# A change to a kernel

A Trainium2 kernel in raw Bass. Each change is traced through the code before it is run; then its result is given, and at the end why.

## The inputs

From the reference program:

~~~python
D_MODEL = 1024
BATCH = 1
SEQ = 2048
DEPTH = 1
DEC_BATCH = 8
DEC_SEQ = 1
PAST_LEN = 8192
PAGE_SIZE = 128
HEAD_DIM = 128
MIX_WIDTH = D_MODEL
GDN_HEADS = (MIX_WIDTH // 2) // HEAD_DIM
GDN_DK = HEAD_DIM
GDN_DV = HEAD_DIM
GDN_CONV = 4
GDN_CHUNK = 64
GDN_QK = GDN_HEADS * GDN_DK
GDN_V = GDN_HEADS * GDN_DV
GDN_CONV_CH = 2 * GDN_QK + GDN_V
DSA_HEADS = (MIX_WIDTH - GDN_V) // HEAD_DIM
DSA_KV_HEADS = 2
DSA_GROUP = DSA_HEADS // DSA_KV_HEADS
DSA_Q = DSA_HEADS * HEAD_DIM
DSA_KV = DSA_KV_HEADS * HEAD_DIM
IDX_HEADS = 8
IDX_DIM = 64
INDEX_W_SCALE = (IDX_HEADS * IDX_DIM) ** -0.5
TOPK_MAX = 256
Q_BLOCK = 128
NUM_BUCKETS = 32
MAX_DISTANCE = 128
D_FF = 2816
FFN_CONV = 3
EPS = 1e-6
_SPLIT_SIZES = (GDN_CONV_CH, GDN_V, GDN_HEADS, GDN_HEADS, DSA_Q, DSA_KV, DSA_KV, IDX_HEADS * IDX_DIM, IDX_DIM, IDX_HEADS)
D_IN = sum(_SPLIT_SIZES)
SPLIT_POINTS = tuple(int(p) for p in np.cumsum(_SPLIT_SIZES)[:-1])
kernel_name = 'hybrid_gdn_dsa_convffn_step'
~~~

The reference program's inputs, by name, type and shape:

~~~text
x_prompt: float32 [1, 2048, 1024]
x_sample: float32 [8, 1, 1024]
cache_k: float32 [1, 640, 128, 2, 128]
cache_v: float32 [1, 640, 128, 2, 128]
cache_idx_k: float32 [1, 640, 128, 64]
state_gdn: float32 [1, 8, 4, 128, 128]
state_gdn_conv: float32 [1, 8, 3, 1536]
state_ffn_conv: float32 [1, 8, 2, 5632]
page_table: int32 [8, 64]
rel_bias: float32 [32, 4]
norm_mix: float32 [1, 1024]
w_in: float32 [1, 1024, 3664]
gdn_conv_w: float32 [1, 4, 1536]
gdn_a_log: float32 [1, 4]
gdn_dt_bias: float32 [1, 4]
gdn_out_norm: float32 [1, 128]
q_norm: float32 [1, 128]
k_norm: float32 [1, 128]
w_out: float32 [1, 1024, 1024]
norm_ffn: float32 [1, 1024]
w_up: float32 [1, 1024, 5632]
ffn_conv_w: float32 [1, 3, 5632]
ffn_conv_b: float32 [1, 5632]
w_down: float32 [1, 2816, 1024]
~~~

## The kernel

This version passes the check below. Parts that the changes do not touch are left out, as marked.

~~~python
from contextlib import ExitStack, contextmanager
import itertools
import math
import numpy as np
import concourse.bass as bass
from concourse import mybir
F32 = mybir.dt.float32
F32R = mybir.dt.float32r
BF16 = mybir.dt.bfloat16
I32 = mybir.dt.int32
U32 = mybir.dt.uint32
ALU = mybir.AluOpType
# ... lines 13 to 15 left out
P = 128
SEQ, DEC, D = 2048, 8, 1024
KD = D // P
NT = SEQ // P
# ... lines 20 to 22 left out
HD = 128
GH = 4
QH, KVH = 4, 2
# ... lines 26 to 42 left out
NSEL = 256
PAST, PAGE = 8192, 128
NPAGE = PAST // PAGE
# ... lines 46 to 52 left out
BUCKETS = 32
def bucket_starts():
    n = np.arange(1, 256)
    half = BUCKETS // 2
# ... lines 57 to 61 left out
    def __init__(self, eng, sem):
        self.eng, self.sem, self.n, self.base, self.per = eng, sem, 0, 0, None
        self.total = 0
# ... lines 65 to 70 left out
        self.base, self.n, self.per, self.count = self.start + i * per, 0, per, count
    def leave(self):
        assert self.n == self.per, f"{self.n} steps in a turn, not {self.per}"
        self.total = self.base = self.start + self.per * self.count
        self.total, self.n = self.start + self.per * self.count, 0
        self.base = self.total
class Ctx:
    def __init__(self, nc, stack, name):
        self.nc, self.stack, self.name, self.all = nc, stack, name, []
    def sb(self, name, shape, dt=F32):
        return self.stack.enter_context(self.nc.sbuf_tensor(f"{self.name}_{name}", shape, dt))
    def ps(self, name, shape, dt=F32):
        return self.stack.enter_context(self.nc.psum_tensor(f"{self.name}_p_{name}", shape, dt))
    def sem(self, name):
        s = self.stack.enter_context(self.nc.semaphore(f"{self.name}_{name}"))
        self.all.append(s)
        return s
# ... lines 88 to 141 left out
        last = dve.tensor_scalar(K.near[:, h, :], ge, diff[:, 0, h:h + 1], None, ALU.mult)
# ... lines 143 to 167 left out
        s_w, s_gain, s_sum, s_mean, s_root, s_inv, s_norm, s_turn, s_ht, s_mm, s_out, s_span, s_step = (
            c.sem(n) for n in "w gain sum mean root inv norm turn ht mm out span step".split())
# ... lines 170 to 337 left out
def channels(nc, K, w_in, conv_w, conv_state, outs):
# ... lines 339 to 344 left out
    PER = 3 + 2
# ... lines 346 to 356 left out
    with phase(nc, "chan") as (c, stack):
# ... lines 358 to 364 left out
        rows = c.sb("rows", [DEC * 3, CONV_CH])
# ... lines 366 to 371 stand in the diff
        s_w, s_st = K.s_w_chan, c.sems("st")
        s_flat = c.sems("flat", BANKS)
        held = [acc[0][:, i * KD * P:(i + 1) * KD * P].rearrange("p (k n) -> p k n", k=KD) for i in range(2)]
# ... lines 375 to 380 left out
        def _(sp):
# ... lines 382 to 387 left out
            for i in range(2):
                sp.dma_start(held[i], wv[:, :, C_IQ + (2 + i) * P:C_IQ + (3 + i) * P]).then_inc(s_held[i], 16)
            sp.dma_start(rows[:, :], conv_state).then_inc(s_past, 16)
# ... lines 391 to 396 stand in the diff
                keep = min(cols.stop, SEQ) - cols.start
# ... lines 398 to 404 left out
            sp.dma_start(K.d_iq[:, :, SEQ:TOK].rearrange("m p r -> p m r"), iqs[:, :, :]).then_inc(s_state, 16)
# ... lines 406 to 517 left out
        def _(dve):
# ... lines 519 to 536 left out
            for u in range(FROM):
                g, m = divmod(u, IQS)
                cols, at = plain(g), m * WIDTH
                keep = min(cols.stop, SEQ) - cols.start
# ... lines 541 to 546 left out
            dve.wait_ge(s_kept, 1)
# ... lines 548 to 553 stand in the diff
                        if idx == 0:
# ... lines 555 to 559 left out
class Events(dict):
    def __init__(self, c):
        super().__init__()
        self.c = c
# ... lines 564 to 566 left out
PAIRS = DEC // 2
SIDE = 16
QUARTERS = 4
def mix(nc, K, x_prompt, x_sample, w_out, norm_ffn, w_up, up_conv_w, up_conv_b):
    with phase(nc, "mix") as (c, stack):
        two = lambda name, shape, dt=F32: [c.sb(f"{name}{b}", shape, dt) for b in range(2)]
# ... lines 573 to 734 left out
def ffn_up(nc, K, w_up, w_down, conv_state, outs):
    PAST = DEC * 2
# ... lines 737 to 740 left out
        two = lambda name, shape, dt=F32: [c.sb(f"{name}{b}", shape, dt) for b in range(2)]
# ... lines 742 to 750 left out
        S = {n: c.sem(n) for n in ("parth partl zero tturn taps mm free hist step silu res").split()}
# ... lines 752 to 891 left out
            step = Steps(dve, S["step"])
# ... lines 893 to 923 left out
        PER = NT + 1
# ... lines 925 to 942 left out
        def tiles(o, g):
            first = o * PER + g * TG + (g > 1)
            return range(first, o * PER + (g + 1) * TG + (g > 0))
# ... lines 946 to 1089 left out
class Select:
    RING = 3
    def __init__(self, c, K, pairs, stored, count):
        self.c, self.K, self.pairs, self.stored, self.count_for = c, K, list(pairs), stored, count
        two = lambda name, shape, dt=F32: [c.sb(f"{name}{b}", shape, dt) for b in range(2)]
# ... lines 1095 to 1101 stand in the diff
        self.trial, self.other, self.miss = (c.sb(n, [P, 2], I32) for n in ("trial", "other", "miss"))
        self.flip, self.sgn = c.sb("flip", [P, 1], I32), c.sb("sgn", [P, 1], I32)
        self.count, self.signs, self.normal = c.sb("count", [P, 2]), c.sb("signs", [P, 1]), c.sb("normal", [P, 1])
        self.p_sc = [c.ps(f"sc{i}", [P, 512]) for i in range(2)]
        self.S = {n: c.sem(f"sel_{n}") for n in "score relu sum own tried signs step left".split()}
        self.s_iq, self.s_out = c.sems("sel_iq"), c.sem("sel_out")
    def tiles(self):
        return [(p, b, 2 * p + b) for p in self.pairs for b in range(2)]
# ... lines 1110 to 1112 left out
        return sum(len(self.units(u)) for _, _, u in self.tiles() if u < t)
# ... lines 1114 to 1117 left out
    w_step = staticmethod(lambda p: 1.0 + 2.3 * (2 * p + 1) / 16)
# ... lines 1119 to 1125 stand in the diff
        for s_stored in self.stored:
            sp.wait_ge(s_stored, self.count_for(t))
        for half in range(2):
            sp.dma_start(self.iq[t % 2][half * ID:(half + 1) * ID, :, :, :].bitcast(F32).rearrange("d a h n -> d (a h) n"),
                         self.K.d_iq2[:, :, :, t * P:(t + 1) * P].rearrange("a h d n -> d (a h) n")).then_inc(self.s_iq[t % 2], 16)
    def sync(self, sp):
        S = self.S
        for b in range(2):
            self.fetch(sp, 2 * self.pairs[0] + b)
        for p in self.pairs:
            for b in range(2):
                for _, kc in self.units(2 * p + b):
# ... lines 1138 to 1143 stand in the diff
                t = 2 * p + b
                yield self.w_mask(t)
# ... lines 1146 to 1152 stand in the diff
            for b in range(2):
                t = 2 * p + b
                pe.wait_ge(self.s_iq[b], 32 * (p - self.pairs[0] + 1))
                for u, (h, kc) in enumerate(self.units(t)):
# ... lines 1157 to 1159 left out
                        pe.wait_ge(S["relu"], n - 1)
# ... lines 1161 to 1166 stand in the diff
                yield self.w_mask(2 * p + b)
    def scalar(self, act):
        S = self.S
        for p in self.pairs:
            for b in range(2):
                t = 2 * p + b
                for u, (h, kc) in enumerate(self.units(t)):
                    n, cols = self.first(t) + u, self.cols(t, kc)
                    width = cols.stop - cols.start
                    act.wait_ge(S["score"], n + 1)
                    if n >= self.RING:
# ... lines 1178 to 1183 stand in the diff
                act.activation(self.signed[:, 0:nk], self.sc[1][:, 0:nk], ACT.Sign, scale=-1.0,
                               bias=self.trial[:, 1:2].bitcast(F32), accum_out=self.signs[:, :]).then_inc(S["signs"], 1)
# ... lines 1186 to 1188 left out
    def vector(self, dve):
        K, S = self.K, self.S
        trial, other, miss, count, signs = self.trial, self.other, self.miss, self.count, self.signs
        step = Chain(dve, S["step"])
        step(dve.tensor_scalar(self.iw[:, :, :], K.small[:, :, 2 * GH + ID:], INDEX_SCALE, None, ALU.mult))
        for p in self.pairs:
            for b in range(2):
# ... lines 1196 to 1200 left out
                for u, (h, kc) in enumerate(self.units(t)):
# ... lines 1202 to 1205 left out
                    if h == 0:
                        dve.tensor_scalar(s[:, cols], r, w, None, ALU.mult).then_inc(S["sum"], 1)
                    else:
                        dve.wait_ge(S["sum"], n - chunks + 1)
                        dve.scalar_tensor_tensor(out=s[:, cols], in0=r, scalar=w, in1=s[:, cols], op0=ALU.mult, op1=ALU.add)\
                           .then_inc(S["sum"], 1)
                    if u + 1 == len(self.units(t)):
                        own = s[:, t * P:(t + 1) * P]
                        dve.wait_ge(S["sum"], n + 1)
                        dve.tensor_tensor(own, own, K.below[:, 384:512], ALU.min).then_inc(S["own"], 1)
# ... lines 1216 to 1221 stand in the diff
                dve.wait_ge(S["tried"], q * 33 + m + 1)
                bit = 31 - m
                last = dve.tensor_scalar(self.tie[:, 0:na], self.sc[0][:, 0:na], trial[:, 0:1].bitcast(F32), None, ALU.is_ge, ALU.add,
                                         accum_out=count[:, 0:1])
# ... lines 1226 to 1231 left out
                dve.wait_ge(S["signs"], q * 32 + m + 1)
# ... lines 1233 to 1235 left out
                    dve.tensor_scalar(trial[:, :], trial[:, :], 1 << 30, None, ALU.bitwise_xor).then_inc(S["tried"], 1)
# ... lines 1237 to 1241 left out
            for b in range(2):
                t = 2 * p + b
                nk = (t + 1) * P
                s, level, tie, order = self.sc[b][:, 0:nk], trial[:, b:b + 1].bitcast(F32), self.tie[:, 0:nk], self.order[:, 0:nk]
# ... lines 1246 to 1262 left out
                if self.nth(t):
                    dve.wait_ge(self.s_out, 16 * self.nth(t))
# ... lines 1265 to 1270 stand in the diff
    def until(self, share):
        while self.at < share * self.total:
            step = next(self.stream, None)
            if step is None:
                return
            self.at += step
    def spend(self, w):
        self.spent += w
        self.until(self.spent / self.first)
    def rest(self):
        for _ in self.stream:
            pass
class Attention:
    RING, LAG, DEEP = 3, 2, 3
    W_S, W_T, W_E = 1.2, 1.2, 1.6
    def __init__(self, c, K, tiles):
        self.c, self.K, self.tiles = c, K, tiles
        self.NS = len(tiles) * QH
        most = (max(tiles) + 1) * P
        two = lambda name, shape, dt=F32: [c.sb(f"a_{name}{b}", shape, dt) for b in range(2)]
        self.kt, self.v, self.s_kv = K.a_kt, K.a_v, K.s_kv
        self.qin, self.qg = two("qin", [P, QH, P]), two("qg", [P, QH, P])
        self.left = two("left", [P, most], BF16)
        self.tri, self.shut = c.sb("a_tri", [P, P], BF16), c.sb("a_shut", [P, P], BF16)
        self.lg = [c.sb(f"a_lg{i}", [P, most]) for i in range(self.DEEP)]
        self.pt = [c.sb(f"a_pt{i}", [P, 4, P]) for i in range(self.RING)]
        self.ob, self.ot = two("ob", [P, QH, HD]), two("ot", [P, QH, P])
        self.gain = c.sb("a_gain", [P, 1])
        self.sq = c.sb("a_sq", [P, QH, P])
        self.rq = c.sb("a_rq", [P, self.NS])
        self.bias, self.sums, self.inv = (c.sb(f"a_{n}", [P, self.NS]) for n in ("bias", "sums", "inv"))
        self.p_l = [c.ps(f"a_l{i}", [P, 512]) for i in range(2)]
        self.p_t, self.p_o = c.ps("a_t", [P, 4, P]), c.ps("a_o", [P, 512])
        self.S = {n: c.sem(f"a_{n}") for n in ("gain sq mean root scale consts qg lg evac max exp turn copied pv took step").split()}
        self.s_q, self.s_left, self.s_st = c.sems("a_q"), c.sems("a_left"), c.sems("a_st")
# ... lines 1306 to 1321 left out
        return sum(self.groups(m) for m in range(n))
    def turns(self, s):
        return self.units(min(max(s - self.LAG, 0), self.NS)) + sum(self.extra(u) for u in range(s)) + 1
    def total(self):
        return self.units(self.NS) * (self.W_S + self.W_T) + (self.NS + self.LAG + 1) * self.W_E
# ... lines 1327 to 1329 left out
        K, S = self.K, self.S
# ... lines 1331 to 1367 left out
    def finished(self, sp):
        for b in range(2):
            sp.wait_ge(self.s_st[b], len(self.tiles) // 2 * 16)
    def tensor(self, pe):
        K, S = self.K, self.S
# ... lines 1373 to 1446 left out
        K, S = self.K, self.S
# ... lines 1448 to 1513 left out
        dve.tensor_scalar(part, part, SCALE, None, ALU.mult).then_inc(self.S["scale"], 1)
    def vector(self, dve):
        K, S = self.K, self.S
        step = Chain(dve, S["step"])
# ... lines 1518 to 1549 left out
        S = self.S
# ... lines 1551 to 1569 left out
class Delta:
# ... lines 1571 to 1574 left out
    def __init__(self, c, K, out_gain, state_out):
        self.c, self.K, self.out_gain, self.state_out = c, K, out_gain, state_out
        two = lambda name, shape: [c.sb(f"{name}{b}", shape) for b in range(2)]
        HW = self.HW
        self.raw, self.z = K.rule_raw, two("z", HW)
        self.kwd, self.kn, self.vb = two("kwd", [P, 2 * GH, P]), two("kn", HW), two("vb", HW)
        self.er, self.et, self.el = two("er", HW), two("et", HW), two("el", HW)
        self.at, self.atm, self.x, self.xt = two("at", HW), two("atm", HW), two("x", HW), two("xt", HW)
        self.y = [two(f"y{i}", HW) for i in range(2)]
        self.st = c.sb("st", [P, 2, 24])
        self.gain = c.sb("gain", [P, 1])
        self.A, self.B = ([c.ps(f"{n}{b}", HW) for b in range(2)] for n in "AB")
        self.S = {n: c.sem(n) for n in ("gain zero gb sq ss sums root row er dif dec eup qd turnk kn kwd turnv vb back kh gram sys syst at "
                                        "first blank mask yv ycopy prod upd wt wtc vnew vnc kv kvo state osq mean oroot on outt res step").split()}
        self.s_raw, self.s_z, self.s_st = K.s_raw, c.sems("ldz"), c.sems("st")
        self.steps = 0
    def total(self, pairs):
        early = self.W_SUMS + self.W_ROWS + self.W_TURN_K + self.W_TURN_V + self.W_BACK + self.W_GRAM + self.W_SYS
        late = self.W_WT + self.W_VNEW + self.W_KVO + self.W_NORM + self.W_OUT
        return 2 * len(pairs) * (early + (LEVELS - 1) * (self.W_YV + self.W_PROD) + late)
# ... lines 1595 to 1606 left out
        S, N = self.S, self.N
# ... lines 1608 to 1641 left out
    def tensor(self, pe, side, pairs):
        K, S, A, B = self.K, self.S, self.A, self.B
# ... lines 1644 to 1761 left out
        S, A, B, st = self.S, self.A, self.B, self.st
# ... lines 1763 to 1829 left out
        K, S = self.K, self.S
# ... lines 1831 to 1884 left out
        K, S, A, B, st = self.K, self.S, self.A, self.B, self.st
        step = Chain(dve, S["step"], self.steps)
# ... lines 1887 to 1996 left out
    def __init__(self, c, K, a_log, dt_bias, p_cum, p_all):
        self.c, self.K, self.a_log, self.dt_bias = c, K, a_log, dt_bias
        self.x, self.pos, self.e = (c.sb(f"g_{n}", [P, TILES, GH]) for n in ("x", "pos", "e"))
        self.bias = c.sb("g_bias", [P, 2, GH])
        self.rowi, self.coli, self.both, self.shifted = (c.sb(f"g_{n}", [P, P], I32) for n in ("rowi", "coli", "both", "shifted"))
        self.p_cum, self.p_all = p_cum, p_all
        self.S = {n: c.sem(f"g_{n}") for n in "load step abs exp one ln g cum cum_exp iota sig alog diff freed ready".split()}
    flat = staticmethod(lambda t: t[:, :, :].rearrange("p t h -> p (t h)"))
    def sync(self, sp):
        sp.dma_start(self.bias[:, 0, :], self.dt_bias.broadcast_to([P, GH])).then_inc(self.S["load"], 16)
        sp.dma_start(self.bias[:, 1, :], self.a_log.broadcast_to([P, GH])).then_inc(self.S["load"], 16)
# ... lines 2008 to 2011 left out
        K, S, flat, x, pos, e, bias = self.K, self.S, self.flat, self.x, self.pos, self.e, self.bias
        step = Chain(dve, S["step"])
# ... lines 2014 to 2039 left out
        K = self.K
# ... lines 2041 to 2046 left out
    def scalar(self, act):
        K, S, flat = self.K, self.S, self.flat
        act.wait_ge(S["load"], 32)
        act.activation(self.bias[:, 1, :], self.bias[:, 1, :], ACT.Exp).then_inc(S["alog"], 1)
        act.activation(K.beta[:, :, :], K.small[:, :, GH:2 * GH], ACT.Exp, scale=-1.0).then_inc(S["sig"], 1)
        act.wait_ge(S["abs"], 1)
        act.activation(self.e[:, :, :], self.x[:, :, :], ACT.Exp).then_inc(S["exp"], 1)
        act.wait_ge(S["one"], 1)
        act.activation(self.e[:, :, :], self.e[:, :, :], ACT.Ln).then_inc(S["ln"], 1)
        act.wait_ge(S["diff"], 1)
        act.activation(flat(K.bexp), flat(K.decay_sum), ACT.Exp).then_inc(S["cum_exp"], 1)
        act.activation(flat(K.glast), flat(K.glast), ACT.Exp).then_inc(S["cum_exp"], 1)
        act.activation(K.kdec[:, :, :], K.kdec[:, :, :], ACT.Exp).then_inc(S["cum_exp"], 1)
    def tensor(self, pe):
        K, S, flat = self.K, self.S, self.flat
# ... lines 2062 to 2065 left out
class Chain:
    def __init__(self, eng, sem, n=0):
        self.eng, self.sem, self.n = eng, sem, n
    def __call__(self, ins):
        self.n += 1
        ins.then_inc(self.sem, 1)
        self.eng.wait_ge(self.sem, self.n)
# ... lines 2073 to 2078 stand in the diff
    VALS = 4
    NC = DEC * QH
    BLOCKS = QUARTERS * PAIRS
    W_PREP, W_SCORE, W_RULE, W_SEARCH, W_SLOT, W_ATTEND = 3.0, 2.6, 2.0, 2.4, 5.0, 2.4
# ... lines 2083 to 2089 stand in the diff
        self.wrow = c.sb("wrow", [P, DEC, IH])
# ... lines 2091 to 2094 left out
        self.row, self.nhit, self.count, self.need, self.tierow, self.newtie = (
            small(n) for n in "row nhit count need tierow newtie".split())
        self.trial, self.other, self.miss = (small(n, I32) for n in "trial other miss".split())
# ... lines 2098 to 2101 left out
        self.side, self.nextkey, self.page = c.sb("side", [P, SIDE]), c.sb("nextkey", [P, PAGE]), c.sb("page", [P, 1])
# ... lines 2103 to 2108 left out
        with ExitStack() as part:
            self.slot_tiles(Ctx(c.nc, part, c.name))
# ... lines 2111 to 2122 stand in the diff
        R = self.R
        self.tie, self.order = c.sb("tie", [P, PAIRS, PAGE]), c.sb("order", [P, PAIRS, PAGE])
# ... lines 2125 to 2131 left out
    def slot_tiles(self, c):
# ... lines 2133 to 2139 left out
        self.left = [c.sb(f"left{b}", [P, self.HALF, 2, SIDE], BF16) for b in range(2)]
        self.right = [c.sb(f"right{b}", [P, self.HALF, self.VALS, SIDE], BF16) for b in range(2)]
        self.boxes = c.sb("boxes", [2 * SIDE, self.VALS, PAIRS, SIDE])
        self.own = c.sb("own", [P, SIDE])
        self.picked = c.sb("picked", [P, QUARTERS, self.VALS * PAIRS, SIDE])
# ... lines 2145 to 2151 stand in the diff
        self.nprod, self.ln, self.top, self.mx, self.tot, self.share = (c.sb(n, four) for n in "nprod ln top mx tot share".split())
# ... lines 2153 to 2155 left out
        self.bias = c.sb("bias", [P, self.BLOCKS, QH])
# ... lines 2157 to 2161 left out
    def total(self):
        return (2 * self.W_PREP + (self.UNITS + 2) * self.W_SCORE + self.RULE_STEPS * self.W_RULE + (self.ROUNDS + 2) * self.W_SEARCH
                + self.SLOT_STEPS * self.W_SLOT + self.ATTEND_STEPS * self.W_ATTEND)
    flat = staticmethod(lambda t: t[:, :, :].rearrange("p a b -> p (a b)"))
    flat4 = staticmethod(lambda t: t[:, :, :, :].rearrange("p q i h -> p (q i h)"))
    pair = staticmethod(lambda t: t[:, :, :, :].rearrange("p q i h -> p q (i h)"))
# ... lines 2168 to 2176 stand in the diff
                             K.d_iq[:, hp * ID:(hp + 1) * ID, SEQ:TOK].rearrange("m d b -> d m b")).then_inc(S["iq"], 16)
        for _ in range(2):
            yield self.W_PREP
        sp.dma_start(self.raw[:, :, :], K.d_qkv[:, :, SEQ:TOK].rearrange("m p r -> p m r")).then_inc(S["load"], 16)
        sp.dma_start(self.z[:, :, :], K.d_z[:, :, SEQ:TOK].rearrange("m p r -> p m r")).then_inc(S["load"], 16)
        sp.dma_start(self.out_gain[:, :], self.ins["gdn_out_norm"].rearrange("l (p o) -> (l p) o", o=1)).then_inc(S["load"], 16)
        sp.dma_start(self.q[:, :, :], K.d_q[:, :, SEQ:TOK].rearrange("m p r -> p m r")).then_inc(S["q"], 16)
        sp.dma_start(self.q_gain[:, :], K.q_gain).then_inc(S["q"], 16)
        for _ in range(self.UNITS + 2):
# ... lines 2186 to 2190 left out
        for _ in range(self.RULE_STEPS):
# ... lines 2192 to 2199 left out
        for _ in range(self.ROUNDS + 2):
            yield self.W_SEARCH
        for _ in range(self.SLOT_STEPS):
            yield self.W_SLOT
        for _ in range(self.ATTEND_STEPS):
            yield self.W_ATTEND
        sp.wait_ge(S["out"], 1)
        sp.dma_start(K.d_mix[GH:, :, SEQ:TOK].rearrange("m p r -> p m r"), self.out[:, :, :]).then_inc(S["outst"], 16)
    def finished(self, sp):
# ... lines 2209 to 2219 stand in the diff
        K, S = self.K, self.S
# ... lines 2221 to 2231 left out
        pool.affine_select(out=v, in_=v, compare_op=ALU.is_ge, fill=0.0, base=SIDE - 1, pattern=[[-1, QUARTERS * P]],
                           channel_multiplier=SIDE).then_inc(S["spread"], 1)
# ... lines 2234 to 2241 stand in the diff
            yield self.W_RULE
        for _ in range(self.ROUNDS + 2):
            yield self.W_SEARCH
        for _ in range(self.SLOT_STEPS):
            yield self.W_SLOT
# ... lines 2247 to 2255 stand in the diff
                yield self.W_ATTEND
        for _ in range(self.ATTEND_STEPS - 2 * QUARTERS):
# ... lines 2258 to 2265 left out
    def scalar(self, act):
        for _ in range(2):
            yield self.W_PREP
        yield from self.score_scalar(act)
        yield from self.rule_scalar(act)
        for _ in range(self.ROUNDS + 2):
            yield self.W_SEARCH
        for _ in range(self.SLOT_STEPS):
            yield self.W_SLOT
        yield from self.attend_scalar(act)
    def vector(self, dve):
        step = Chain(dve, self.S["step"])
        yield from self.prepare_vector(dve, step)
        yield from self.score_vector(dve)
        yield from self.rule_vector(dve, step)
        yield from self.search_vector(dve, step)
        yield from self.slot_vector(dve, step)
        yield from self.attend_vector(dve, step)
    def prepare_tensor(self, pe):
        K, S, bank = self.K, self.S, self.bank
# ... lines 2286 to 2291 left out
    def prepare_vector(self, dve, step):
        K, S, bank = self.K, self.S, self.bank
        iqs, bd, wd, wrow, rel, snew = self.iqs, self.bd, self.wd, self.wrow, self.rel, self.snew
# ... lines 2295 to 2316 left out
        dve.wait_ge(S["wread"], 1)
# ... lines 2318 to 2320 left out
        two = snew[:, :].rearrange("p (i q) -> p i q", q=2)
# ... lines 2322 to 2324 left out
    def score_tensor(self, pe):
        K, S, bank = self.K, self.S, self.bank
# ... lines 2327 to 2339 stand in the diff
                if u == 0:
                    pe.wait_ge(S["bd"], 1)
                    pe.wait_ge(S["wread"], 1)
                pe.wait_ge(S["copy"], u + 1)
                if u >= 2:
                    pe.wait_ge(S["mul"], u - 1)
# ... lines 2346 to 2348 left out
                last.then_inc(S["score"], 1)
            yield self.W_SCORE
    def score_scalar(self, act):
        S = self.S
# ... lines 2353 to 2360 left out
        S = self.S
        for step in range(self.UNITS + 2):
# ... lines 2363 to 2374 left out
                dve.tensor_reduce(self.s[:, u // self.PER, at:at + 8], self.part[u % 2][:, :, :], AX.X, ALU.add).then_inc(S["sum"], 1)
# ... lines 2376 to 2379 left out
        K, S, bank, R = self.K, self.S, self.bank, self.R
# ... lines 2381 to 2415 left out
        yield self.W_RULE
# ... lines 2417 to 2422 stand in the diff
        act.activation(self.eg[:, :], self.bank[0][:, 0:R], ACT.Exp).then_inc(S["eg"], 1)
# ... lines 2424 to 2426 left out
        for _ in range(8):
# ... lines 2428 to 2430 left out
        for _ in range(self.RULE_STEPS - 10):
            yield self.W_RULE
    def rule_vector(self, dve, step):
        K, S, bank, R = self.K, self.S, self.bank, self.R
# ... lines 2435 to 2450 left out
        step(dve.scalar_tensor_tensor(out=self.qn[:, :], in0=heads_of(0), scalar=HD ** -0.5, in1=flat(sq)[:, 0:R], op0=ALU.mult, op1=ALU.mult))
# ... lines 2452 to 2454 left out
        for _ in range(1 + self.READS):
# ... lines 2456 to 2728 left out
    def attend_vector(self, dve, step):
# ... lines 2730 to 2802 left out
        for h in range(QH):
# ... lines 2804 to 2813 stand in the diff
    with phase(nc, "keys_of") as (c_kv, stack_kv):
        K.a_kt, K.a_v = c_kv.sb("kt", [P, KVH, SEQ]), c_kv.sb("v", [P, NT, KVH * HD])
        K.s_kv = c_kv.sems("kv", 4)
        K.rule_raw = [c_kv.sb(f"raw{b}", [P, 3 * GH, P]) for b in range(2)]
        K.s_raw, K.s_open = c_kv.sems("raw"), c_kv.sem("open")
        with phase(nc, "step") as (c, stack):
            few = TILES * GH
# ... lines 2821 to 2833 stand in the diff
            def _(pe):
                gate.tensor(pe)
                alongside(att.tensor(pe), beside(sample.tensor(pe)))
# ... lines 2837 to 2843 stand in the diff
                sample.begin(pool)
                alongside(att.gpsimd(pool), beside(sample.gpsimd(pool)))
            @block.vector
# ... lines 2847 to 2853 stand in the diff
            att2 = Attention(c, K, LATE)
            pairs = range(NT // 2)
# ... lines 2856 to 2883 left out
def build(nc, ins, outs):
    K = Held()
    def scratch(name, shape, dt=F32):
        return nc.dram_tensor(f"scratch_{name}", shape, dt, kind="Internal").ap()
# ... lines 2888 to 2896 left out
    with ExitStack() as held:
        def keep(name, shape, dt=F32, stack=held):
            return stack.enter_context(nc.sbuf_tensor(name, shape, dt))
        K.ident, K.ones = keep("ident", [P, P]), keep("ones", [P, P])
        K.s_page = [held.enter_context(nc.semaphore(f"page{b}")) for b in range(2)]
        K.s_k, K.s_v = (held.enter_context(nc.semaphore(n)) for n in ("gathered_k", "gathered_v"))
        K.s_w_chan = [held.enter_context(nc.semaphore(f"w_chan{b}")) for b in range(2)]
        K.s_first_m, K.s_first_w = (held.enter_context(nc.semaphore(n)) for n in ("first_m", "first_w"))
        right = held.enter_context(ExitStack())
        K.on_right = lambda name, shape: right.enter_context(nc.sbuf_tensor(name, shape, F32, side="right"))
        K.w_mix = ins["w_out"].rearrange("l k n -> (l k) n")
        with ExitStack() as mixer:
            K.upto, K.before, K.after = (keep(name, [P, P], F32, mixer) for name in ("upto", "before", "after"))
            K.below = keep("below", [P, 896], F32, mixer)
# ... lines 2911 to 2916 stand in the diff
            with ExitStack() as hidden:
                K.ht = keep("ht", [P, KD, COLS], F32, hidden)
# ... lines 2919 to 2921 left out
                with ExitStack() as early:
                    K.k, K.v = (keep(name, [P, TILES, KVH * HD], F32, early) for name in ("k", "v"))
# ... lines 2924 to 2929 stand in the diff
                per_token = lambda name: keep(name, [P, TILES, GH], F32, rule)
# ... lines 2931 to 2976 left out
def kernel(**inputs):
# ... lines 2978 to 2985 left out
    for name, shape in _OUTS:
        outs[name] = nc.dram_tensor(f"out_{name}", shape, F32, kind="ExternalOutput").ap().rearrange(_FLAT[name])
# ... lines 2988 to 2990 left out
~~~

## The check

Each version is built for the chip and then run in the instruction-level simulator with its race detector on. The run must end, and the outputs must be finite and agree with the reference within bounds. A version can fail by a data race, a semaphore race, a deadlock, NaN or inf, wrong values, a read of memory that it has not written, or a refusal by the build. The simulator fills memory that was never written with NaN and refuses most reads of bytes that still belong to an earlier tile.

## Change 1, to the kernel above

~~~diff
--- before.py
+++ after.py
@@ -366,6 +366,7 @@
         p_g = [c.ps(f"g{b}", [P, 512]) for b in range(BANKS)]
         p_x = c.ps("x", [P, 512])
         s_taps, s_zero, s_step, s_state, s_past = (c.sem(n) for n in ("taps", "zero", "step", "state", "past"))
+        s_pid, s_half = c.sem("pid"), c.sem("half")
         s_held, s_iqst = c.sems("held"), c.sems("iqst", IQS)
         s_mm, s_high, s_lo, s_evac, s_hist, s_conv, s_silu = (c.sem(n) for n in ("mm", "high", "lo", "evac", "hist", "conv", "silu"))
         s_old, s_kept, s_tail = (c.sem(n) for n in ("old", "kept", "tail"))
@@ -391,6 +392,8 @@
             for i in range(4):
                 sp.dma_start(taps[:, i, :], conv_w[i, :].rearrange("(m p) -> p m", p=P), allow_slow_non_contiguous=True)\
                   .then_inc(s_taps, 16)
+            for req in range(2):
+                sp.dma_start(K.pid[req * NPAGE:(req + 1) * NPAGE, :], K.page_table[req], allow_slow_non_contiguous=True).then_inc(s_pid, 16)
             for u in range(FROM):
                 g, m = divmod(u, IQS)
                 cols, at = plain(g), m * WIDTH
@@ -548,6 +551,10 @@
             for b in range(2):
                 dve.memset(pre[b][:, 0:3], 0.0).then_inc(s_zero, 1)
             dve.wait_ge(s_taps, 64)
+            dve.wait_ge(s_pid, 32)
+            dve.tensor_scalar(K.page_half[:, :, 0], K.pid[:, :], 1, None, ALU.logical_shift_left).then_inc(s_half, 1)
+            dve.tensor_scalar(K.page_half[:, :, 1], K.pid[:, :], 1, 1, ALU.logical_shift_left, ALU.bitwise_or).then_inc(s_half, 1)
+            dve.wait_ge(s_half, 2)
             for n in range(IQS, CHUNKS):
                 for idx in range(NG):
                     if idx < 4 and n > IQS and kind(n - 1)[0] == "conv":
@@ -1095,7 +1102,8 @@
         self.iq = two("iq", [P, 2, IH, P], F32R)
         self.iw = c.sb("iw", [P, TILES, IH])
         self.r = [c.sb(f"r{i}", [P, 512]) for i in range(self.RING)]
-        self.sc = two("sc", [P, SEQ])
+        self.sc = K.last_sc
+        self.searched = self.pairs[:-1]
         self.tie, self.signed = c.sb("tie", [P, SEQ], BF16), c.sb("signed", [P, SEQ], BF16)
         self.order = c.sb("order", [P, SEQ])
         self.left = c.sb("left", [P, SEQ], BF16)
@@ -1119,7 +1127,7 @@
     w_mask = staticmethod(lambda t: 1.0 + 12.7 * (t + 1) / 16)
     def total(self):
         score = sum(self.w_score(t, kc) for _, _, t in self.tiles() for _, kc in self.units(t))
-        return score + sum(32 * self.w_step(p) for p in self.pairs) + sum(self.w_mask(t) for _, _, t in self.tiles())
+        return score + sum(32 * self.w_step(p) + self.w_mask(2 * p) + self.w_mask(2 * p + 1) for p in self.searched)
     def fetch(self, sp, t):
         if self.nth(t) >= 2:
             sp.wait_ge(self.S["score"], self.first(t - 1))
@@ -1138,6 +1146,8 @@
                     yield self.w_score(2 * p + b, kc)
                 if p < self.pairs[-1]:
                     self.fetch(sp, 2 * p + 2 + b)
+            if p not in self.searched:
+                return
             for m in range(32):
                 yield self.w_step(p)
             for b in range(2):
@@ -1146,7 +1156,7 @@
                 sp.wait_ge(S["left"], self.nth(t) + 1)
                 sp.dma_start(self.K.d_left[t, :, 0:(t + 1) * P], self.left[:, 0:(t + 1) * P]).then_inc(self.s_out, 16)
     def finished(self, sp):
-        sp.wait_ge(self.s_out, 32 * len(self.pairs))
+        sp.wait_ge(self.s_out, 32 * len(self.searched))
     def tensor(self, pe):
         S = self.S
         for p in self.pairs:
@@ -1161,6 +1171,8 @@
                     pe.matmul(out, self.iq[b][:, 0, h, :], self.K.ik2[:, cols], start=True, stop=False)
                     pe.matmul(out, self.iq[b][:, 1, h, :], self.K.ik2[:, cols], start=False, stop=True).then_inc(S["score"], 1)
                     yield self.w_score(t, kc)
+            if p not in self.searched:
+                return
             for m in range(32):
                 yield self.w_step(p)
             for b in range(2):
@@ -1178,6 +1190,8 @@
                         act.wait_ge(S["sum"], n - self.RING + 1)
                     act.activation(self.r[n % self.RING][:, 0:width], self.p_sc[n % 2][:, 0:width], ACT.Relu).then_inc(S["relu"], 1)
                     yield self.w_score(t, kc)
+            if p not in self.searched:
+                return
             nk = (2 * p + 2) * P
             for m in range(32):
                 act.wait_ge(S["tried"], (p - self.pairs[0]) * 33 + m + 1)
@@ -1216,6 +1230,8 @@
                     yield self.w_score(t, kc)
             na, nb = (2 * p + 1) * P, (2 * p + 2) * P
             q = p - self.pairs[0]
+            if p not in self.searched:
+                return
             dve.wait_ge(S["own"], 2 * q + 2)
             dve.memset(trial[:, :].bitcast(F32), 0.0).then_inc(S["tried"], 1)
             for m in range(32):
@@ -1265,6 +1281,88 @@
                 dve.scalar_tensor_tensor(out=self.left[:, 0:nk], in0=s, scalar=level, in1=tie, op0=ALU.is_lt, op1=ALU.add)\
                    .then_inc(S["left"], 1)
                 yield self.w_mask(t)
+class LastSearch:
+    NA, NB = (NT - 1) * P, NT * P
+    def __init__(self, c, K):
+        self.K, self.sc = K, K.last_sc
+        self.tie, self.signed = c.sb("l_tie", [P, SEQ], BF16), c.sb("l_signed", [P, SEQ], BF16)
+        self.left = [self.signed, self.sc[0][:, :].bitcast(BF16)]
+        self.trial, self.other, self.miss = (c.sb(f"l_{n}", [P, 2], I32) for n in ("trial", "other", "miss"))
+        self.flip, self.sgn = c.sb("l_flip", [P, 1], I32), c.sb("l_sgn", [P, 1], I32)
+        self.count, self.signs, self.normal = c.sb("l_count", [P, 2]), c.sb("l_signs", [P, 1]), c.sb("l_normal", [P, 1])
+        self.s_tried, self.s_signs, self.s_step, self.s_left, self.s_out = (
+            c.sem(f"l_{n}") for n in ("tried", "signs", "step", "left", "out"))
+    W_COUNT, W_TRIAL, W_MASK = 1.0, 1.0, 3.0
+    def total(self):
+        return 32 * (self.W_COUNT + self.W_TRIAL) + 2 * self.W_MASK
+    def sync(self, sp):
+        for m in range(32):
+            yield self.W_COUNT
+            yield self.W_TRIAL
+        for b in range(2):
+            yield self.W_MASK
+            nk = (NT - 2 + b + 1) * P
+            sp.wait_ge(self.s_left, b + 1)
+            sp.dma_start(self.K.d_left[NT - 2 + b, :, 0:nk], self.left[b][:, 0:nk]).then_inc(self.s_out, 16)
+    def finished(self, sp):
+        sp.wait_ge(self.s_out, 32)
+    def scalar(self, act):
+        for m in range(32):
+            act.wait_ge(self.s_tried, m + 1)
+            act.activation(self.signed[:, 0:self.NB], self.sc[1][:, 0:self.NB], ACT.Sign, scale=-1.0,
+                           bias=self.trial[:, 1:2].bitcast(F32), accum_out=self.signs[:, :]).then_inc(self.s_signs, 1)
+            yield self.W_COUNT
+            yield self.W_TRIAL
+        for b in range(2):
+            yield self.W_MASK
+    def vector(self, dve):
+        trial, other, miss, count = self.trial, self.other, self.miss, self.count
+        step = Chain(dve, self.s_step)
+        dve.memset(trial[:, :].bitcast(F32), 0.0).then_inc(self.s_tried, 1)
+        for m in range(32):
+            bit = 31 - m
+            dve.wait_ge(self.s_tried, m + 1)
+            last = dve.tensor_scalar(self.tie[:, 0:self.NA], self.sc[0][:, 0:self.NA], trial[:, 0:1].bitcast(F32), None,
+                                     ALU.is_ge, ALU.add, accum_out=count[:, 0:1])
+            if 0 < bit < 31:
+                dve.tensor_scalar(other[:, :], trial[:, :], 1 << (bit - 1), None, ALU.bitwise_xor)
+            elif bit == 0:
+                dve.tensor_copy(other[:, :], trial[:, :])
+            step(last)
+            step(dve.tensor_scalar(miss[:, 0:1], count[:, 0:1], float(NSEL), None, ALU.is_lt))
+            yield self.W_COUNT
+            dve.wait_ge(self.s_signs, m + 1)
+            step(dve.tensor_scalar(miss[:, 1:2], self.signs[:, :], float(self.NB - 2 * NSEL), None, ALU.is_gt))
+            if m == 0:
+                step(dve.tensor_scalar(trial[:, :], miss[:, :], 31, 31, ALU.logical_shift_left, ALU.arith_shift_right))
+                dve.tensor_scalar(trial[:, :], trial[:, :], 1 << 30, None, ALU.bitwise_xor).then_inc(self.s_tried, 1)
+            else:
+                dve.scalar_tensor_tensor(out=trial[:, :], in0=miss[:, :], scalar=bit, in1=other[:, :],
+                                         op0=ALU.logical_shift_left, op1=ALU.bitwise_xor).then_inc(self.s_tried, 1)
+            yield self.W_TRIAL
+        dve.wait_ge(self.s_tried, 33)
+        for b in range(2):
+            nk = (NT - 2 + b + 1) * P
+            s, level, tie, left = self.sc[b][:, 0:nk], trial[:, b:b + 1].bitcast(F32), self.tie[:, 0:nk], self.left[b][:, 0:nk]
+            if b == 1:
+                dve.wait_ge(self.s_left, 1)
+                dve.tensor_scalar(self.sgn[:, :], trial[:, 1:2], 31, 1, ALU.arith_shift_right, ALU.bitwise_or)
+                step(dve.tensor_scalar(tie, s, level, None, ALU.is_gt, ALU.add, accum_out=count[:, 1:2]))
+                step(dve.tensor_scalar(self.flip[:, :], count[:, 1:2], float(NSEL), None, ALU.is_ge))
+                step(dve.tensor_scalar(self.flip[:, :], self.flip[:, :], 31, 31, ALU.logical_shift_left, ALU.arith_shift_right))
+                step(dve.tensor_tensor(self.sgn[:, :], self.sgn[:, :], self.flip[:, :], ALU.bitwise_and))
+                step(dve.tensor_tensor(trial[:, 1:2], trial[:, 1:2], self.sgn[:, :], ALU.add))
+                step(dve.tensor_scalar(self.flip[:, :], trial[:, 1:2], 0x7F800000, None, ALU.bitwise_and))
+                step(dve.tensor_scalar(self.normal[:, :], self.flip[:, :].bitcast(F32), 0.0, None, ALU.is_gt))
+                step(dve.tensor_tensor(level, level, self.normal[:, :], ALU.mult))
+            step(dve.tensor_scalar(tie, s, level, None, ALU.is_gt, ALU.add, accum_out=count[:, b:b + 1]))
+            dve.tensor_scalar(count[:, b:b + 1], count[:, b:b + 1], -1.0, float(NSEL), ALU.mult, ALU.add)
+            step(dve.tensor_scalar(tie, s, level, None, ALU.is_equal))
+            step(dve.tensor_scalar(left, s, level, None, ALU.is_lt))
+            step(dve.tensor_tensor_scan(s, tie, tie, 0.0, ALU.add, ALU.bypass))
+            step(dve.scalar_tensor_tensor(out=tie, in0=s, scalar=count[:, b:b + 1], in1=tie, op0=ALU.is_gt, op1=ALU.mult))
+            dve.tensor_tensor(left, left, tie, ALU.add).then_inc(self.s_left, 1)
+            yield self.W_MASK
 class Beside:
     def __init__(self, stream, total, first=1.0):
         self.stream, self.total, self.at, self.first, self.spent = stream, total, 0.0, first, 0.0
@@ -2073,6 +2171,7 @@
 class Sample:
     R = GH * DEC
     UNITS, PER = PAIRS * PAGE // 8, PAGE // 8
+    HALVES, EACH = 2 * PAIRS, PAGE // 16
     ROUNDS = 33
     HALF = PAGE // 2
     BOXES = 2 * PAIRS
@@ -2083,7 +2182,7 @@
     def __init__(self, c, K, ins, outs, bank):
         self.c, self.K, self.ins, self.outs = c, K, ins, outs
         self.bank = bank
-        self.pid = c.sb("pid", [P, PAIRS], I32)
+        self.pid = K.pid
         self.iqs = c.sb("iqs", [P, IH // 2, 2, DEC])
         self.bd = c.sb("bd", [P, PAIRS, 2, 2, IH])
         self.wd, self.wsel = c.sb("wd", [DEC, DEC, IH]), c.sb("wsel", [P, PAIRS, 2, IH])
@@ -2111,12 +2210,12 @@
         with ExitStack() as part:
             self.attend_tiles(Ctx(c.nc, part, c.name))
         self.S = {n: c.sem(f"s_{n}") for n in (
-            "pid iq wd bd w wread turn copy score mul sum "
+            "iq wd bd w wread turn copy score mul sum "
             "load state diag gates sq ss inv eg rs columns read vnew osq turned apart upd usum oss oinv ors mixed stored "
             "row total iota cut spread taken before left right box boxes spreadmm slots "
             "q asq ass ainv aroot newp newl lnread aturn acopy used maxed mturn mdiag mxb sub exp sums pv tot out outst step").split()}
     def score_tiles(self, c):
-        self.pages = [c.sb(f"pages{b}", [P, PAGE // 2, P]) for b in range(2)]
+        self.pages = [c.sb(f"pages{b}", [P, PAGE // 4, P]) for b in range(2)]
         self.turned = [c.sb(f"turned{b}", [P, 4, P]) for b in range(2)]
         self.part = [c.sb(f"part{b}", [P, 8, 2 * IH]) for b in range(2)]
     def rule_tiles(self, c):
@@ -2145,7 +2244,8 @@
         self.got = c.sb("got", [P, QUARTERS, self.VALS, PAIRS])
         self.at = c.sb("at", [P, QUARTERS, PAIRS])
     def attend_tiles(self, c):
-        self.kg, self.vg = c.sb("kg", [P, QUARTERS, PAIRS, KVH * HD]), c.sb("vg", [P, QUARTERS, PAIRS, KVH * HD])
+        self.kg = c.sb("kg", [P, QUARTERS, PAIRS, KVH * HD])
+        self.vg = self.kg
         self.ktn = c.sb("ktn", [P, self.BLOCKS, KVH, P])
         self.own_bias = c.sb("own_bias", [P, QH])
         four = [P, 2, PAIRS, QH]
@@ -2168,9 +2268,6 @@
     by_req = staticmethod(lambda ap: ap.rearrange("p (i q) -> p q i", q=2))
     def sync(self, sp):
         K, S, outs = self.K, self.S, self.outs
-        table = self.ins["page_table"].rearrange("(i q) c -> q c i", q=2)
-        for req in range(2):
-            sp.dma_start(self.pid[req * NPAGE:(req + 1) * NPAGE, :], table[req], allow_slow_non_contiguous=True).then_inc(S["pid"], 16)
         for k in range(2):
             for hp in range(2):
                 sp.dma_start(self.iqs[k * ID:(k + 1) * ID, :, hp, :],
@@ -2209,11 +2306,12 @@
         sp.wait_ge(self.S["stored"], 80)
         sp.wait_ge(self.S["outst"], 16)
     def fetch_pages(self, pool, i):
-        cache = self.ins["cache_idx_k"].rearrange("l n p d -> (l n) (p d)")
+        cache = self.ins["cache_idx_k"].rearrange("l n (h p) d -> (l n h) (p d)", h=2)
+        pair, half = divmod(i, 2)
         pool.indirect_dma_start(self.pages[i % 2][:, :, :].rearrange("p a b -> p (a b)"), None, cache,
-                                bass.IndirectOffsetOnAxis(ap=self.pid[:, i:i + 1].bitcast(U32), axis=0)).then_inc(self.K.s_page[i % 2], 16)
+                                bass.IndirectOffsetOnAxis(ap=self.K.page_half[:, pair, half:half + 1].bitcast(U32), axis=0))\
+            .then_inc(self.K.s_page[i % 2], 16)
     def begin(self, pool):
-        pool.wait_ge(self.S["pid"], 32)
         for i in range(2):
             self.fetch_pages(pool, i)
     def gpsimd(self, pool):
@@ -2234,8 +2332,8 @@
         yield self.W_PREP
         for u in range(self.UNITS + 2):
             yield self.W_SCORE
-            i = u // self.PER + 2
-            if (u + 1) % self.PER == 0 and i < PAIRS:
+            i = u // self.EACH + 2
+            if (u + 1) % self.EACH == 0 and i < self.HALVES:
                 pool.wait_ge(S["turn"], u + 1)
                 self.fetch_pages(pool, i)
         for _ in range(self.RULE_STEPS):
@@ -2247,9 +2345,10 @@
         pool.wait_ge(S["slots"], 1)
         ks, vs = (self.ins[n].rearrange("l n p g d -> (l n p) (g d)") for n in ("cache_k", "cache_v"))
         for src, buf, sem in ((ks, self.kg, K.s_k), (vs, self.vg, K.s_v)):
+            values = sem is K.s_v
             for m in range(QUARTERS):
                 for i in range(PAIRS):
-                    if buf is self.vg and i % 2 == 0:
+                    if values and i % 2 == 0:
                         pool.wait_ge(S["aturn"], (m * PAIRS + i) // 2 + 1)
                     pool.indirect_dma_start(buf[:, m, i, :], None, src,
                                             bass.IndirectOffsetOnAxis(ap=K.row[:, m, i:i + 1].bitcast(U32), axis=0)).then_inc(sem, 16)
@@ -2327,13 +2426,13 @@
         for step in range(self.UNITS + 2):
             u = step
             if u < self.UNITS:
-                i = u // self.PER
-                if u % self.PER == 0:
+                i = u // self.EACH
+                if u % self.EACH == 0:
                     pe.wait_ge(K.s_page[i % 2], i // 2 * 16 + 16)
                 if u >= 2:
                     pe.wait_ge(S["copy"], u - 1)
                 for k in range(4):
-                    last = pe.transpose(bank[u % 2][:, k * P:(k + 1) * P], self.pages[i % 2][:, u % self.PER * 4 + k, :], K.ident[:, :])
+                    last = pe.transpose(bank[u % 2][:, k * P:(k + 1) * P], self.pages[i % 2][:, u % self.EACH * 4 + k, :], K.ident[:, :])
                 last.then_inc(S["turn"], 1)
             u = step - 1
             if 0 <= u < self.UNITS:
@@ -2417,6 +2516,7 @@
     def rule_scalar(self, act):
         S, R = self.S, self.R
         act.wait_ge(S["load"], 48)
+        act.wait_ge(S["sum"], self.UNITS)
         act.activation(self.sq[:, :, :], self.raw[:, 0:2 * GH, :], ACT.Square).then_inc(S["sq"], 1)
         yield self.W_RULE
         act.wait_ge(S["gates"], 1)
@@ -2804,10 +2904,12 @@
             last = dve.tensor_tensor(by_req(self.out[:, h, :]), share[:, :, :, h], tot[:, :, :, h], ALU.mult)
         last.then_inc(S["out"], 1)
         yield self.W_ATTEND
-def alongside(main, side):
+def alongside(main, *sides):
     for w in main:
-        side.spend(w)
-    side.rest()
+        for side in sides:
+            side.spend(w)
+    for side in sides:
+        side.rest()
 AHEAD = 3
 EARLY, LATE = tuple(range(4, 12)), (12, 0, 13, 1, 14, 2, 15, 3)
 def heads(nc, K, ins, outs):
@@ -2821,13 +2923,16 @@
             bank = [c.ps(f"s{i}", [P, 512]) for i in range(4)]
             gate = Gates(c, K, ins["gdn_a_log"], ins["gdn_dt_bias"], bank[2][:, 0:few], bank[3][:, 0:few])
             att = Attention(c, K, EARLY)
+            last = LastSearch(c, K)
             sample = Sample(c, K, ins, outs, bank)
             beside = lambda stream: Beside(stream, sample.total(), att.total())
+            searching = lambda stream: Beside(stream, last.total(), att.total())
             block = open_block(nc, stack, c)
             @block.sync
             def _(sp):
                 gate.sync(sp)
-                alongside(att.sync(sp, {-1: (0, 1), 6: (2,), 20: (3,)}), beside(sample.sync(sp)))
+                alongside(att.sync(sp, {-1: (0, 1), 6: (2,), 20: (3,)}), searching(last.sync(sp)), beside(sample.sync(sp)))
+                last.finished(sp)
                 att.finished(sp)
                 sample.finished(sp)
             @block.tensor
@@ -2837,7 +2942,7 @@
             @block.scalar
             def _(act):
                 gate.scalar(act)
-                alongside(att.scalar(act), beside(sample.scalar(act)))
+                alongside(att.scalar(act), searching(last.scalar(act)), beside(sample.scalar(act)))
             @block.gpsimd
             def _(pool):
                 gate.gpsimd(pool)
@@ -2847,7 +2952,8 @@
             def _(dve):
                 gate.vector(dve)
                 dve.wait_ge(gate.S["ready"], 1)
-                alongside(att.vector(dve), beside(sample.vector(dve)))
+                alongside(att.vector(dve), searching(last.vector(dve)), beside(sample.vector(dve)))
+        K.last_scores.close()
         K.w_first, K.m_first = K.on_right("w_first", [P, AHEAD, D]), K.on_right("m_first", [P, KD, P])
         with phase(nc, "mid") as (c, stack):
             rule = Delta(c, K, ins["gdn_out_norm"].rearrange("l (p o) -> (l p) o", o=1), outs["p_gdn"].rearrange("h k v -> k h v"))
@@ -2911,6 +3017,8 @@
             K.rb = keep("rb", [P, BUCKETS, QH], F32, mixer)
             K.near = keep("near", [P, QH, 256], F32, mixer)
             constants(nc, K, ins["rel_bias"])
+            K.pid, K.page_half = keep("pid", [P, PAIRS], I32, mixer), keep("page_half", [P, PAIRS, 2], I32, mixer)
+            K.page_table = ins["page_table"].rearrange("(i q) c -> q c i", q=2)
             K.vlast = keep("vlast", [P, KVH * HD], F32, mixer)
             K.ktlast, K.iklast = keep("ktlast", [P, KVH, P], F32, mixer), keep("iklast", [P, P], F32, mixer)
             K.small = keep("small", [P, TILES, SMALL], F32, mixer)
@@ -2924,6 +3032,8 @@
                     K.kt = keep("kt", [P, KVH, SEQ], F32, early)
                     project(nc, K, ins["x_prompt"].rearrange("b t d -> (b t) d"), ins["x_sample"].rearrange("b t d -> (b t) d"),
                             ins["norm_mix"].rearrange("l d -> (l d)"), w_in, ins["k_norm"].rearrange("l d -> (l d)"), outs)
+                K.last_scores = held.enter_context(ExitStack())
+                K.last_sc = [K.last_scores.enter_context(nc.sbuf_tensor(f"last_sc{b}", [P, SEQ - P + b * P], F32, side="right")) for b in range(2)]
                 channels(nc, K, w_in, ins["gdn_conv_w"].rearrange("l j n -> (l j) n"),
                          ins["state_gdn_conv"].rearrange("l b j n -> (l b j) n"), outs)
             with ExitStack() as rule:
~~~

### Trace

1. Hunks in order.
   - `channels`: two semaphores, two page-table DMAs into `K.pid`, and two DVE shifts into `K.page_half`.
   - `Select`: `sc` becomes `K.last_sc`. The last pair is scored but not searched, and `total`, `finished` and four streams follow.
   - New `LastSearch`: two bf16 tiles, small tiles and five semaphores.
   - `Sample`: `HALVES, EACH`, `pid = K.pid`, half-size `pages`, `vg = kg`, and the `pid` semaphore, DMAs and wait removed. The fetch index becomes a half-page row. There is a new `sum` wait in `rule_scalar`.
   - `alongside` takes several sides, and `heads` wires them in on sync, scalar and vector.
   - `K.pid`, `K.page_half` and the right-side `last_sc` are allocated and later closed.

2. Page table. SP copies `K.page_table[req]`, shape [64, 4], to rows 0..63 and then 64..127, giving `s_pid` = 32. DVE waits for 32, so both DMAs are complete. Half 0 is `pid << 1` and half 1 is `(pid << 1) | 1`. `wait_ge(s_half, 2)` follows. Both ops are bitwise on I32, which the Trainium skill's raw-bit mode keeps exact. The old wait on `S["pid"]` goes together with its DMAs. `begin` reads `page_half` in a later phase. The code of `phase` is left out, but `K.small` crosses the same boundary. Closed on printed lines.

3. Does the index match the view? `"l n (h p) d -> (l n h) (p d)"` with h=2 makes row `2*page + half`, of 64*64 = 4096 floats. The buffer is [P, 32, 128] = 4096 floats. `divmod(i, 2)` sends i=0..7 to pairs 0..3. PE unit u reads `pages[(u//8) % 2][:, u%8*4+k]`: u=0 reads 0..3, u=7 reads 28..31, u=8 reads the other buffer. UNITS = 4*128//8 = 64 = 8*8. The score destination still uses `u // self.PER` with PER=16, and unit u still covers tokens u%16*8 onward. Closed.

4. Slot reuse and counts of `s_page`. Fetch 2 is issued at u=7 after `turn >= 8`, when all reads of `pages[0]` by units 0..7 are complete. PE then waits at u=16 for `16 // 8 = 2`, `2//2*16+16` = 32. The last fetch, i=7, comes at u=47 after `turn >= 48`, and PE at u=56 waits for 64. Fetch i+2 follows a transpose that itself waited for fetch i, so no two DMAs are in flight on one semaphore. PE never needs a fetch that sits later in Pool's stream. Closed.

5. Select's last pair. `searched` is `pairs[:-1]`. In pair 6, `fetch` brings tiles 14 and 15, and all engines run the scoring units of pair 7. Each stream then returns before its 32 trial yields: sync, PE, ACT and DVE all carry the same test. `total` drops the same trials and masks. `finished` waits for 32 per searched pair, matching two 16-increments per pair. The DVE return skips the wait on `own`, and the minimum on the diagonal was the last write. Its first reader is in the next phase. The construction of `Select` is left out. If the last pair is 7, tiles 14 and 15 remain in `sc[0]` and `sc[1]`.

6. Is `sc[0]`, now 1920 columns, long enough? Its largest tile is t=14 with nk = 15*128 = 1920, and `sc[1]` has 2048 for t=15. The diagonal slice for t=14 is 1792:1920. The body of `cols` is left out, but `width = cols.stop - cols.start` varies and masks stop at nk. In bounds.

7. LastSearch trial loop. `memset` gives `s_tried` = 1. At m=0 DVE counts `sc[0]` over 1920 while ACT reads `sc[1]` over 2048. After `s_signs >= 1`, `trial` is rewritten, so ACT's bias read has completed. At m=1, `other = trial ^ (1<<29)` and `miss << 30` is xored in. At m=31, `other` is a copy and the shift is 0. `s_tried` ends at 33. `other` has no increment of its own, but later stepped instructions complete after it on a queue the Trainium skill calls strict FIFO. The sign threshold `NB - 2*NSEL` is less-minus-greater at a count of 256, which is correct away from ties. The b=1 block moves the level one step when the count above it is already at least 256, which handles the half-counted ties.

8. Do the mask buffers collide? `left[0]` is `signed`. It is written after `s_tried >= 33`, which follows `s_signs >= 32`, so ACT is done. `left[1]` is `sc[0]` as bf16: 3840 elements, 2048 used. It is first written in b=1, after `wait_ge(s_left, 1)`, when the scan of b=0 and its reader have completed. The DMA of b=0 reads `signed`, which b=1 leaves alone. The in-place `tie` update reads `s` and `count`, both behind steps. Kept ties have rank at most 256 minus the count above. Rank beyond that becomes 1 and is added to `is_lt`. Correct.

9. Who reads `d_left[14]` and `[15]`? `EARLY` is 4..11 and `LATE` holds 12..15. `last.finished` waits for 32 before the phase ends, and `LATE` runs in "mid". `K.last_scores.close()` stands between, before `w_first` and `m_first`, so right-side allocation stays last-in first-out on the printed lines.

10. Deadlock through the new interleaving? ACT segment 2m needs DVE's increment in segment 2m-1. DVE segment 2m+1 needs ACT's segment 2m. SP's mask segments follow 64 yields, each `wait_ge(s_left, b + 1)` sitting in the segment after a yield of `W_MASK`. All three engines put `searching` before `sample`, in spending and in `rest`, with the same totals. PE and Pool have no part in the search. One order serves all engines. Closed.

11. `vg = kg`. Keys are all issued first. The values of block 4m wait for `aturn >= 2m+1`, and block 4m+2 for 2m+2, the last being 8. A bank of 512 columns holds four transposes, two blocks with two heads, which agrees with eight increments. The test `values = sem is K.s_v` keeps keys from waiting. The PE lines incrementing `aturn` are left out. Another reader of `kg` after its transpose would be a fault, and no printed line shows one.

12. Overlaid parts. Score tiles shrink to 32 KiB of pages plus 4 KiB `turned` plus 1 KiB `part`, so later rule tiles can meet `turned` and `part`. ACT's first rule write now waits for `sum >= 64`. `sum` reaches 64 at DVE step 65, the last of UNITS+2, one segment earlier, so there is no cycle. The state DMA's wait and the tile order are left out. The small attend tiles move down 16 KiB and may meet slot tiles; key data come only after `slots`, but ACT's first attend lines are not printed.

13. Space. "step" gains 15872 bytes of scores and about 8.3 KiB of search tiles. The overlay loses up to 32 KiB of pages, bounded by the slot part; the attend part loses 16 KiB itself. In `channels` the scores shrink by 512 bytes. The full total cannot be formed.

14. No printed line yields a fault. The riskiest new access is the value gather into `kg`, closed by `pool.wait_ge(S["aturn"], (m * PAIRS + i) // 2 + 1)`. Next is ACT's write over the score tiles, closed by `act.wait_ge(S["sum"], self.UNITS)`. The remaining risk is an unordered overlay access in lines left out. The forecast is a pass.

Verdict before the run: it passes the check (chance of passing: 76 in 100).

### Result

The version passed the check. It also gave the right result on a Trainium2 chip.

## Why change 1 passed

A near version failed with a data race:

~~~text
RaceCondition: Single-core race (core 0)
WRITE(step_sq) without proper synchronization with prior op READ(step_part0) which is DVE instruction #2235, but this WRITE is only synchronized with DVE instructions through #2234.
Prior Instruction I-13401 : DVE TensorReduce wait:S[step_s_mul]>=61 out=[dt.float32@step_s_set+480:[[512, 128], [1, 8]]] in=[dt.float32@step_part0_set:[[128, 128], [16, 8], [1, 16]]] op=AluOpType.add axis=AxisListType.X  update:S[step_s_sum]++1
[cut]
~~~

From that version to this one:

~~~diff
--- before.py
+++ after.py
@@ -2517,4 +2517,5 @@
         S, R = self.S, self.R
         act.wait_ge(S["load"], 48)
+        act.wait_ge(S["sum"], self.UNITS)
         act.activation(self.sq[:, :, :], self.raw[:, 0:2 * GH, :], ACT.Square).then_inc(S["sq"], 1)
         yield self.W_RULE
~~~

The risk is in storage reuse. Each `pages` buffer shrinks from [P, 64, 128] to [P, 32, 128] floats, 32 KiB to 16 KiB, so `turned` and `part` sit lower. The near version's message shows `step_sq` overlapping `step_part0`. That `sq` formerly fell inside the larger `pages` area is likely, as the tile order is left out.

The instruction named reads `step_part0` after `S[step_s_mul]>=61` and writes at +480. Since 480 = 3*128 + 96, it is the reduce of unit 60, which raises `sum` to 61. The write to `step_sq` is likely ScalarE's Square in `rule_scalar`. Before the added line only `act.wait_ge(S["load"], 48)` stood in front of it in `rule_scalar`, and that counts input DMAs. Per the message, the write was ordered with VectorE only through #2234, one short of the reader, #2235.

`act.wait_ge(S["sum"], self.UNITS)` asks for 64. Each reduce adds one on completion, so all reads of both `part` buffers, unit 62's last read of `part0` among them, finish before `sq` is written. It cannot hang: the reduces belong to the scoring steps, ahead of the rule on VectorE.

The deciding rule, from the message, is that a write over reused bytes must be ordered after every reader of the old tile.

The trace in hindsight. Step 12 decided it: it saw that smaller pages let rule tiles meet `turned` and `part`, and closed that with the wait for `sum >= 64`, the very line whose absence raced. Its sizes hold: 32 + 4 + 1 KiB. 

Step 14 ranked the gather into `kg` first; the near version's run shows the `sq` overlay was a real break. Steps 11, 12 and 13 leaned on left-out lines: the increments of `aturn`, the tile order, ScalarE's first attend lines and the space total. The pass settles these for the simulator and build, and the chip run gave the right result separately.

To carry over. When a tile in a reused region shrinks, check which old tiles the next stage's first writes now cover, and that each writing engine waits for the last reader of those tiles, not only for its own inputs.
